# A change to a kernel

A Trainium2 kernel in raw Bass. Each change is traced through the code before it is run; then its result is given, and at the end why.

## The inputs

From the reference program:

~~~python
D_MODEL = 1024
BATCH = 1
SEQ = 1024
DEPTH = 1
DEC_BATCH = 8
DEC_SEQ = 16
PAST_LEN = 1024
CHUNK = 64
N_HEADS = 8
HEAD_DIM = 64
ATTN_W = N_HEADS * HEAD_DIM
N_IDX_HEADS = 8
IDX_DIM = 64
TOPK_MAX = 256
CONV_CH = 512
CONV_K = 31
FFN_HIDDEN = -(-8 * D_MODEL // (3 * 256)) * 256
NUM_BUCKETS = 32
MAX_DISTANCE = 128
Q_BLOCK = 128
EPS = 1e-6
NEG = -1e30
IN_SIZES = (ATTN_W, ATTN_W, ATTN_W, N_IDX_HEADS * IDX_DIM, IDX_DIM, N_IDX_HEADS, 2 * CONV_CH, D_MODEL, D_MODEL)
IN_COLS = 3 * ATTN_W + N_IDX_HEADS * IDX_DIM + IDX_DIM + N_IDX_HEADS + 2 * CONV_CH + 2 * D_MODEL
kernel_name = "hybrid_dsa_conformer_stream_step"
_drawn_inputs = setup_inputs
def setup_inputs(seed: int = 0) -> dict:
    key = jax.random.key(seed)
    ks = jax.random.split(key, 26)
    f32 = jnp.float32
    def nrm(k, shape, scale):
        return jax.random.normal(k, shape, f32) * scale
    def gain(k, shape):
        return 1.0 + 0.05 * jax.random.normal(k, shape, f32)
    return {
        "x_prompt": nrm(ks[0], (BATCH, SEQ, D_MODEL), 1.0),
        "x_sample": nrm(ks[1], (DEC_BATCH, DEC_SEQ, D_MODEL), 1.0),
        "cache_k": nrm(ks[2], (DEPTH, DEC_BATCH, PAST_LEN, N_HEADS, HEAD_DIM), 1.0),
        "cache_v": nrm(ks[3], (DEPTH, DEC_BATCH, PAST_LEN, N_HEADS, HEAD_DIM), 1.0),
        "cache_idx_k": nrm(ks[4], (DEPTH, DEC_BATCH, PAST_LEN, IDX_DIM), 1.0),
        "state_conv": nrm(ks[5], (DEPTH, DEC_BATCH, CONV_K - 1, CONV_CH), 0.5),
        "rel_bias": nrm(ks[6], (NUM_BUCKETS, N_HEADS), 0.5),
        "norm_mix_g": gain(ks[7], (DEPTH, D_MODEL)),
        "w_in": nrm(ks[8], (DEPTH, D_MODEL, IN_COLS), D_MODEL ** -0.5),
        "q_norm_g": gain(ks[9], (DEPTH, HEAD_DIM)),
        "k_norm_g": gain(ks[10], (DEPTH, HEAD_DIM)),
        "idx_k_norm_g": gain(ks[11], (DEPTH, IDX_DIM)),
        "conv_dw_w": nrm(ks[12], (DEPTH, CONV_K, 1, CONV_CH), CONV_K ** -0.5),
        "conv_dw_b": nrm(ks[13], (DEPTH, CONV_CH), 0.02),
        "conv_ln_g": gain(ks[14], (DEPTH, CONV_CH)),
        "conv_ln_b": nrm(ks[15], (DEPTH, CONV_CH), 0.02),
        "w_conv_out": nrm(ks[16], (DEPTH, CONV_CH, D_MODEL), CONV_CH ** -0.5),
        "w_attn_out": nrm(ks[17], (DEPTH, ATTN_W, D_MODEL), ATTN_W ** -0.5),
        "w_out": nrm(ks[18], (DEPTH, D_MODEL, D_MODEL), D_MODEL ** -0.5),
        "norm_ffn_g": gain(ks[19], (DEPTH, D_MODEL)),
        "w_ffn_gate": nrm(ks[20], (DEPTH, D_MODEL, FFN_HIDDEN), D_MODEL ** -0.5),
        "w_ffn_up": nrm(ks[21], (DEPTH, D_MODEL, FFN_HIDDEN), D_MODEL ** -0.5),
        "w_ffn_down": nrm(ks[22], (DEPTH, FFN_HIDDEN, D_MODEL), FFN_HIDDEN ** -0.5),
    }
def setup_inputs(seed=0):
    import zlib
    import numpy as np
    out = dict(_drawn_inputs(seed))
    spreads = {}
    factors = {'q_norm_g': 8.0, 'conv_dw_b': 4.082, 'conv_ln_g': 2.869, 'conv_ln_b': 7.909}
    for name, (base, spread) in spreads.items():
        noise = np.random.default_rng([zlib.crc32(name.encode()), seed]).standard_normal(out[name].shape)
        drawn = base * np.exp(spread * noise) if base else spread * noise
        out[name] = __import__('jax').numpy.asarray(drawn.astype(out[name].dtype))
    for name, factor in factors.items():
        out[name] = (out[name] * factor).astype(out[name].dtype)
    return out
~~~

## The kernel

This version passes the check below. Parts that the changes do not touch are left out, as marked.

~~~python
import math
from contextlib import ExitStack
import itertools
import numpy as np
import concourse.bass as bass
from concourse import mybir
F32 = mybir.dt.float32
F32R = mybir.dt.float32r
I32 = mybir.dt.int32
U16 = mybir.dt.uint16
U8 = mybir.dt.uint8
ALU = mybir.AluOpType
ACT = mybir.ActivationFunctionType
AX = mybir.AxisListType
P = 128
D = 1024
NP = 1024
NS, QS = 8, 16
PAST = 1024
NTOK = NP + NS * QS
NT = NTOK // P
PB = NP // P
G = 384
NG = NTOK // G
H, HD = 8, 64
HP = H // 2
AW = H * HD
CH = 512
CT = CH // P
CK = 31
HIST = CK - 1
# ... lines 32 to 39 left out
LS = PAST + NS * QS
# ... lines 41 to 44 left out
UP = HIST + NP
US = HIST + QS
NSEL = PB - 1
UW = UP + NS * US
SLAB = 53184
CONVO = 17088
# ... lines 51 to 65 left out
class Chain:
    def __init__(self, eng, sem):
        self.eng, self.sem, self.n, self.base, self.i, self.per = eng, sem, 0, 0, None, 0
    def add(self, ins):
        ins.then_inc(self.sem, 1)
        self.n += 1
    def loop(self, i, per):
        self.base, self.n, self.i, self.per = self.base + self.n, 0, i, per
# ... lines 74 to 76 left out
    def wait(self, but=0):
        at = self.base + self.n - but
        self.eng.wait_ge(self.sem, at if self.i is None else self.i * self.per + at)
    def link(self, ins):
        self.add(ins)
        self.wait()
def build(nc, A, O):
    with ExitStack() as ctx:
        sbuf0 = -(-nc.sbuf_base // 32) * 32
        ps = ctx.enter_context(nc.psum_tensor("ps", [P, 8 * 512], F32))
        def sem(name):
            return ctx.enter_context(nc.semaphore(name))
        at = [0]
        bufs = [0]
        def take(n, off=None):
            if off is None:
                off = at[0]
                at[0] += n
            return place(n, off, F32)
# ... lines 96 to 101 left out
        def bank(b, n=512, w=1):
            return ps[:, 512 * b:512 * (b + w - 1) + n]
# ... lines 104 to 113 left out
        delta = take(QS)
# ... lines 115 to 119 left out
        iwS = small[:, 64:72]
# ... lines 121 to 138 left out
        hT = take(KD * NTOK).rearrange("p (t k c) -> p t k c", t=NT, k=KD)
# ... lines 140 to 144 left out
        scoreS = take(LS)
        uT = take(CT * UW).rearrange("p (j t) -> p j t", j=CT)
        o_w = at[0]
        iqT = take(HP * NTOK, o_q).rearrange("p (c t) -> p c t", c=HP)
        wiq = take(KD * IDXC, o_k).rearrange("p (k c) -> p k c", k=KD)
        xb = take(3 * D, o_w).rearrange("p (s d) -> p s d", s=3)
        hb = take(3 * D, o_w + 3 * D).rearrange("p (s d) -> p s d", s=3)
        o = o_w + 6 * D
        ikcT = take(4 * PAST, o_w + 8 * PAST).rearrange("p (s t) -> p s t", s=4)
        o += 6 * PAST
        ikT = take(NTOK, o)
        o += NTOK
        rl = take(2 * LS, o_w + CONVO + NTOK).rearrange("p (s t) -> p s t", s=2)
# ... lines 158 to 174 stand in the diff
        o = o_gmix + 3 * LS // 4
        thr = place(NSEL, o, I32)
        flip = place(NSEL, o + 8, I32)
        cnt = take(NSEL, o + 16)
        rest = take(NSEL, o + 24)
# ... lines 180 to 182 left out
        assert NSEL <= 8 and o + 50 <= o_gmix + D
        signs = place(LS, o_gmix + LS // 2, U8)
        thrf = thr.bitcast(F32)
        hhi = take_r(KD * NTOK, o_w).rearrange("p (t k c) -> p t k c", t=NT, k=KD)
        hlo = take_r(KD * NTOK, o_h).rearrange("p (t k c) -> p t k c", t=NT, k=KD)
# ... lines 188 to 212 left out
        NLOG = (PB - 2) * H
# ... lines 214 to 329 left out
        def S(name):
            if name not in s:
                s[name] = sem(name)
            return s[name]
        block = ctx.enter_context(nc.Block())
        def tok(t, n=P):
            return bass.ds(t * n, n)
# ... lines 337 to 339 left out
        before = {10: 0, 13: 1, 16: 2, 19: 3, 22: 4, 25: 5, 27: 6, 29: 7}
# ... lines 341 to 364 left out
        def step(i, kind):
# ... lines 366 to 374 left out
        NSIGN = 2
        signed = list(enumerate(select))[NSEL - NSIGN:]
        def qkv_bank(q):
            f, t = divmod(q, NT)
# ... lines 379 to 385 left out
            return 7 * c + at + 1 if m == 0 else 14 * m + 2 * at + c + 1
        def activated(i, what, c):
            at = ("22", "11", "12", "21").index(what)
            return 4 * c + at + 1 if i == 0 else 8 * i + 2 * at + c + 1
        def multiplied(i, what, c):
# ... lines 391 to 396 stand in the diff
        @block.sync
        def _(sp):
            def const(dst, src):
                sp.dma_start(dst, src).then_inc(S("const_in"), 16)
            sp.dma_start(ident, A["ident"]).then_inc(S("first_in"), 16)
            sp.dma_start(gmix, A["norm_mix_g"].partition_broadcast(P)).then_inc(S("first_in"), 16)
            for j in range(3):
                sp.dma_start(xb[:, j], A["x"][tok(j), :]).then_inc(S(f"x_in{j}"), 16)
# ... lines 405 to 411 left out
            const(delta, A["delta"])
# ... lines 413 to 418 left out
                const(st[0:120, c], A["state"][120 * c:120 * c + 120, :])
            with sp.Fori(1, NG) as i:
                for j in range(3):
                    sp.wait_ge(S("h_made"), i * 3 + j - 2)
                    sp.dma_start(xb[:, j], A["x"][tok(i * 3 + j), :]).then_inc(S(f"x_in{j}"), 16)
# ... lines 424 to 431 stand in the diff
            sp.dma_start(A["iw_scr"], iwN[:, NT - 1]).then_inc(S("iw_out"), 16)
            sp.wait_ge(S("iw_out"), 16)
            for h in range(H):
# ... lines 435 to 454 stand in the diff
            for m in range(4, 12):
                sp.wait_ge(S("col_done"), NG * (m - 3))
                col_in(m // 4, m % 4)
            so = O["conv_sample"].rearrange("(s t) c -> s t c", s=NS)
            sp.dma_start(so[:, 0:HIST - QS], A["state"].rearrange("(s t) c -> s t c", s=NS)[:, QS:HIST])\
                .then_inc(S("out_state"), 16)
            sp.wait_ge(S("uo_made"), 2)
            sp.dma_start(so[:, HIST - QS:HIST], uo).then_inc(S("out_state"), 16)
            sp.dma_start(O["conv_prompt"], ut[0:HIST]).then_inc(S("out_state"), 16)
            for t in range(12, NCOL):
                sp.wait_ge(S("col_done"), NG * (t - 3))
                col_in(t // 4, t % 4)
                if t == NCOL - 4:
                    sp.wait_ge(S("mask_made"), 1)
                    sp.dma_start(A["mask_scr"], scoreS).then_inc(S("mask_out"), 16)
            sp.wait_ge(S("col_done"), NG * NCOL)
# ... lines 471 to 490 left out
            for h in range(H):
                r = slice(h * QS, (h + 1) * QS)
                sp.dma_start(biasS[r, PAST - P:PAST], skewed(h)[0:QS, 0:P]).then_inc(S("near_in"), 16)
# ... lines 494 to 510 left out
            def mask_in(st_):
                if st_ >= 2:
                    sp.wait_ge(S("biased"), unit_s[st_ - 2] + 1)
                sp.dma_start(maskS[st_ % 2], A["mask_scr"][st_ * QS:(st_ + 1) * QS].unsqueeze(0)
                             .to_broadcast([H, QS, LS])).then_inc(S(f"maskS_in{st_ % 2}"), 16)
# ... lines 516 to 557 left out
            for t in range(2):
                sp.dma_start(xs[:, t], A["x"][tok(t), :]).then_inc(S(f"x_in{t}"), 16)
# ... lines 560 to 585 left out
            def down_in(n):
# ... lines 587 to 593 left out
                sp.dma_start(fraw[n % 4], f_scr[ct][:, tok(g, G)]).then_inc(S(f"tile_in{n % 4}"), 16)
# ... lines 595 to 606 left out
            def y_out(g):
                for tt in range(3):
                    sp.wait_ge(S("y_made"), g * 6 + tt * 2 + 2)
                    sp.dma_start(O["y"][tok(g * 3 + tt), :], ys[:, tt]).then_inc(S(f"y_out{tt}"), 16)
# ... lines 611 to 617 left out
            sp.wait_ge(S("ik_out"), 16)
# ... lines 619 to 623 left out
        def _(pe):
            mm = nc.tensor.matmul
# ... lines 626 to 630 left out
            def turn_h(i):
                for j in range(3):
                    pe.wait_ge(S("h_made"), i * 3 + j + 1)
                    if i:
                        pe.wait_ge(S("hT_made"), (i * 3 + j - 2) * 2)
                        pe.wait_ge(S("h_high"), x_high(i - 1, j))
# ... lines 637 to 640 left out
            def indexer(i):
                for p, c in enumerate(blocks):
                    if not (i == 0 and p < 2):
                        pe.wait_ge(S("iq_made"), i * NIB + p - 1)
                    if p == 0:
                        pe.wait_ge(S("h_split"), 3 * i + NIQ + 3 if i else 3 + 1)
                    dst = bank(6 + (i * NIB + p) % 2, G) if c < HP else bank(6 + (i * NIB + p) % 2, G)[0:72]
                    for k in range(KD):
                        if i == 0 and p == 1:
                            pe.wait_ge(S("h_split"), 3 + 1 + k + 1)
# ... lines 651 to 657 left out
                    if p == 1 and i + 1 == NG:
                        pe.wait_ge(S("iq_made"), i * NIB + 1)
                        pe.wait_ge(S("hT_made"), 2 * NT)
                        pe.wait_ge(S("h_high"), x_high(i, 2))
# ... lines 662 to 664 left out
                        l.then_inc(S("ik_turned"), 1)
            turn_h(0)
            pe.wait_ge(S("wiq_in"), 64)
            mm(bank(7, RN)[0:H], relb[0:NB], onehot[0:NB]).then_inc(S("bias_done"), 1)
# ... lines 669 to 672 left out
            for c in range(2):
                for j in range(CT):
                    l = nc.tensor.transpose(bank(c)[:, j * P:j * P + 120], st[0:120, c, j * P:(j + 1) * P],
                                            ident[0:120, 0:120])
            l.then_inc(S("state_turned"), 1)
            pe.wait_ge(S("iq_made"), NG * NIB)
            pe.wait_ge(S("ikn_made"), 2)
            for t in range(NT):
# ... lines 681 to 737 stand in the diff
            for j in range(CT):
                nc.tensor.transpose(bank(6)[:, j * P:(j + 1) * P], us[:, j], ident)
            for j in range(CT):
                l = nc.tensor.transpose(bank(7)[0:HIST, j * P:(j + 1) * P], uT[:, j, NP:NP + HIST], ident)
            l.then_inc(S("u_turned"), 1)
            for m in range(2, 4):
                columns(2, m)
            with pe.Fori(3, NCOL // 4) as i:
                for m in range(4):
                    columns(i, m)
            pe.wait_ge(S("col_evac"), NG * NCOL)
# ... lines 749 to 785 left out
            def layer_sums(k, c):
                if k == 0:
                    pe.wait_ge(S("conv_made"), CT)
                    if c:
                        pe.wait_ge(S("d_made"), CT * c)
                else:
# ... lines 792 to 794 left out
                    else:
                        pe.wait_ge(S("d_made"), CT * NG)
# ... lines 797 to 802 left out
            def logits(i, p):
                b, c = pairs[p]
                L = (b + 1) * P
# ... lines 806 to 839 left out
            def weighted(i, p):
# ... lines 841 to 844 left out
                if step(i - 2, "sample") is not None:
                    pe.wait_ge(S("pT_made"), unit_s[step(i - 2, "sample")] + 1)
# ... lines 847 to 985 left out
        def _(act):
# ... lines 987 to 993 left out
            def turned_h(i):
                for j in range(3):
                    act.wait_ge(S("h_turned"), i * 3 + j + 1)
                    for c in range(2):
                        ac(hT[:, i * 3 + j:i * 3 + j + 1, 4 * c:4 * c + 4],
                           bank(2 * j + c).rearrange("p (o k t) -> p o k t", o=1, k=4), ACT.Copy).then_inc(S("hT_made"), 1)
                    if i >= 2:
                        act.wait_ge(S("iq_done"), (i - 1) * (HP + 1))
                    ac(xhi[i % 2][:, j], bank(2 * j, w=2).rearrange("p (k t) -> p k t", k=KD), ACT.Copy)\
                        .then_inc(S("h_high"), 1)
            def weights_high():
                act.wait_ge(S("wiq_in"), 64)
                ac(wikwhi, wikw, ACT.Copy).then_inc(S("h_high"), 1)
                for k in range(KD):
                    ac(wiqhi[:, k], wiq[:, k], ACT.Copy).then_inc(S("h_high"), 1)
# ... lines 1009 to 1011 left out
            for i in range(NG):
                if i + 1 < NG:
                    x_squares(i + 1)
                for p, c in enumerate(blocks):
# ... lines 1016 to 1020 left out
                    l.then_inc(S("iq_made"), 1)
                    if p == 1 and i + 1 < NG:
                        turned_h(i + 1)
                    if p == 1 and i + 1 == NG:
                        act.wait_ge(S("ik_turned"), 1)
                        ac(ikwN[:, 0:5], bank(2, 360).rearrange("p (t c) -> p t c", c=72), ACT.Copy)\
                            .then_inc(S("ikwN_made"), 1)
                        ac(ikwN[:, 5:9], bank(3, 288).rearrange("p (t c) -> p t c", c=72), ACT.Copy)\
                            .then_inc(S("ikwN_made"), 1)
            act.wait_ge(S("state_turned"), 1)
            for c in range(2):
                ac(uT[:, :, UP:].rearrange("p j (s t) -> p j s t", s=NS)[:, :, 4 * c:4 * c + 4, 0:HIST],
                   bank(c).rearrange("p (j t) -> p j t", j=CT)[:, :, 0:120].rearrange("p j (s t) -> p j s t", s=4),
                   ACT.Copy).then_inc(S("state_made"), 1)
            act.wait_ge(S("ik_turned"), 2)
# ... lines 1036 to 1073 stand in the diff
                    ac(signs[:, 0:L], sc, ACT.Sign, scale=-1.0, bias=thrf[:, n:n + 1], accum_out=cnt[:, n:n + 1])\
                        .then_inc(S("signs_made"), 1)
            def columns(t, glu):
                i, m = divmod(t, 4)
                e = m % 2
                if glu and t >= 2:
# ... lines 1080 to 1088 stand in the diff
                        l = ac(gb[:, e, tok(c, G)], bank(3 * (1 - e) + c, G), ACT.Sigmoid)
                    l.then_inc(S("col_evac"), 1)
                if not glu:
                    act.wait_ge(S("col_evac"), (t + 1) * NG)
                    act.dma_start(A["gate_scr"][bass.ds(t - NGLU, 1)].rearrange("o p t -> p (o t)"), gb[:, e])\
                        .then_inc(S(f"rows_out{e}"), 16)
            def qkv_high(f):
                act.wait_ge(S(f"wqkv_in{f % 2}"), 16 * (f // 2 + 1))
                ac(wqhi[f], wraw_[f], ACT.Copy).then_inc(S("qkv_high"), 1)
            for t in range(NCOL):
                columns(t, t < NGLU)
                if t == NGLU + 1:
                    act.wait_ge(S("u_turned"), 1)
                    ac(uo, bank(6), ACT.Copy).then_inc(S("uo_made"), 1)
                    ac(ut[0:HIST], bank(7)[0:HIST], ACT.Copy).then_inc(S("uo_made"), 1)
# ... lines 1104 to 1127 left out
            def turned(q):
                f, t = divmod(q, NT)
                act.wait_ge(S("qk_turned"), q + 1)
                if f < 2:
                    act.dma_start(O["k"][tok(t), HW * f:HW * f + HW], qn[:, q % 3]).then_inc(S(f"k_out{q % 3}"), 16)
                dst = (kT if f < 2 else qT)[:, 2 * (f % 2):2 * (f % 2) + 2, tok(t)]
                src = bank(4 + q % 3, HW).rearrange("p (c t) -> p c t", c=2)
                if f < 2:
                    ac(dst, src, ACT.Copy).then_inc(S("turn_made"), 1)
                else:
                    ac(dst, src, ACT.Copy, scale=qg).then_inc(S("turn_made"), 1)
            def values(t):
                act.wait_ge(S("qkv_done"), 5 * NT + t + 1)
                ac(vN[:, t, 0:HW], qkv_bank(4 * NT + t), ACT.Copy).then_inc(S("vN_low"), 1)
                ac(vN[:, t, HW:AW], qkv_bank(5 * NT + t), ACT.Copy).then_inc(S("vN_made"), 1)
                act.wait_ge(S("vN_low"), t + 1)
                act.wait_ge(S("vN_made"), t + 1)
                act.dma_start(O["v"][tok(t), :], vN[:, t]).then_inc(S(f"v_out{t % 3}"), 16)
            act.wait_ge(S("mask_made"), NSEL)
# ... lines 1147 to 1160 left out
            def layer_norm(k, c):
                if k == 0:
                    act.wait_ge(S("d_made"), CT * (c + 1))
                    if c >= 2:
                        act.wait_ge(S("sqsum_done"), c - 1)
                    ac(sqc[:, c % 2], cT[:, :, tok(c, G)], ACT.Square).then_inc(S("sq_made"), 1)
                else:
                    act.wait_ge(S("mask_out"), 16)
                    act.wait_ge(S("sqsum_done"), c + 1)
                    ac(std[:, tok(c, G)], bank(6, G), ACT.Copy).then_inc(S("std_made"), 1)
# ... lines 1171 to 1306 left out
            def first_product(m, c):
# ... lines 1308 to 1313 left out
                ac(p1t[c] if m % 2 else hidden_block(0, c, 0), bank(4 * c, TH), ACT.Copy).then_inc(S("p1_made"), 1)
# ... lines 1315 to 1351 left out
            for n in range(NG * FT):
# ... lines 1353 to 1359 left out
                ac(fhi[n % 4], fraw[n % 4], ACT.Copy).then_inc(S("w_high"), 1)
                ac(wdhi[n % 4], wdraw[n % 4], ACT.Copy).then_inc(S("w_high"), 1)
        @block.vector
        def _(dve):
            ve = nc.vector
            def low(lo, x, hi):
                return ve.tensor_tensor(lo, x, hi.bitcast(F32), ALU.subtract)
# ... lines 1367 to 1375 left out
            def x_low(i):
                for j in range(3):
                    dve.wait_ge(S("h_high"), x_high(i, j))
                    low(xlo[i % 2][:, j], hT[:, i * 3 + j], xhi[i % 2][:, j]).then_inc(S("h_split"), 1)
# ... lines 1380 to 1383 left out
            ve.tensor_scalar(brow[0:H], bank(7, RN)[0:H], bfar[0:H], None, ALU.subtract).then_inc(S("brow_made"), 1)
            dve.wait_ge(S("h_high"), 3 + 1)
            low(wikwlo, wikw, wikwhi).then_inc(S("h_split"), 1)
            for k in range(KD):
                dve.wait_ge(S("h_high"), 3 + 1 + k + 1)
                low(wiqlo[:, k], wiq[:, k], wiqhi[:, k]).then_inc(S("h_split"), 1)
# ... lines 1390 to 1393 left out
            ve.tensor_scalar(iwN, ikwN[:, :, HD:72], ISC, None, ALU.mult).then_inc(S("iw_made"), 1)
            ch.link(ve.tensor_tensor(ikn[:, :, 0:HD], ikwN[:, :, 0:HD], ikwN[:, :, 0:HD], ALU.mult))
            ve.tensor_reduce(ssq[:, 0:NT], ikn[:, :, 0:HD], AX.X, ALU.add).then_inc(S("ssik_made"), 1)
            dve.wait_ge(S("rik_made"), 1)
            ch.link(ve.tensor_tensor(ikwN[:, :, 0:HD], ikwN[:, :, 0:HD],
                                     rsq[:, 0:NT].unsqueeze(2).to_broadcast([P, NT, HD]), ALU.mult))
            for c in range(2):
                ve.tensor_tensor(ikn[:, :, 64 * c:64 * c + 64], ikwN[:, :, 0:HD],
                                 ikg.unsqueeze(1).to_broadcast([P, NT, HD]), ALU.mult).then_inc(S("ikn_made"), 1)
            dve.wait_ge(S("iq_done"), NG * NIB)
            ch.add(ve.memset(uT[:, :, 0:HIST], 0.0))
            n = 0
            dve.wait_ge(S("iw_made"), 1)
            for b in range(2, PB):
                L = (b + 1) * P
                if b == 4:
# ... lines 1410 to 1416 stand in the diff
                    w = iwN[:, b, h:h + 1]
                    if h == 0:
                        l = ve.tensor_scalar(score[b], rl[:, n % 2, 0:L], w, None, ALU.mult)
                    else:
                        dve.wait_ge(S("term_added"), n)
# ... lines 1422 to 1430 stand in the diff
                        ch.wait(1)
                    ch.add(ve.tensor_scalar(hits[j % 2][:, 0:L], sc, thrf[:, n:n + 1], None, op, ALU.add,
                                            accum_out=cnt[:, n:n + 1]))
                ch.wait()
            tiles = list(enumerate(select))
# ... lines 1436 to 1442 stand in the diff
                count(ALU.is_ge, tiles[own])
                value = -1.0 if bit == 31 else float(1 << bit)
                ch.add(ve.tensor_scalar(flip[:, own], cnt[:, own], float(TOPK), value, ALU.is_lt, ALU.mult))
                dve.wait_ge(S("signs_made"), NSIGN * (32 - bit))
                ch.link(ve.tensor_tensor(diff, cnt[:, other], kvec, ALU.subtract))
                ch.link(ve.tensor_scalar(flip[:, other], diff, 0.0, value, ALU.is_gt, ALU.mult))
# ... lines 1449 to 1455 left out
            dve.wait_ge(S("u_made"), 2 * CT)
# ... lines 1457 to 1467 left out
            for i, n in enumerate([NSEL - 1] + list(range(NSEL - 1))):
                sc, L = select[n]
# ... lines 1470 to 1476 left out
                ve.scalar_tensor_tensor(sc, hit[:, 0:L], NEG, sc, ALU.mult, ALU.add).then_inc(S("mask_made"), 1)
            dve.wait_ge(S("u_turned"), 1)
            dve.wait_ge(S("u_made"), 2 * CT)
            dve.wait_ge(S("mask_out"), 16)
            def conv_tap(j, d):
# ... lines 1482 to 1488 left out
                ch.wait()
# ... lines 1490 to 1493 left out
            def qkv_low(f):
                dve.wait_ge(S("qkv_high"), f + 1)
                low(wqlo[f], wraw_[f], wqhi[f]).then_inc(S("qkv_split"), 1)
# ... lines 1497 to 1510 left out
            def less_mean(c):
                dve.wait_ge(S("csum_done"), c + 1)
                for j in range(CT):
                    ve.scalar_tensor_tensor(cT[:, j, tok(c, G)], bank(6, G), -1.0 / CH, cT[:, j, tok(c, G)],
                                            ALU.mult, ALU.add).then_inc(S("d_made"), 1)
            def over_std(j):
# ... lines 1517 to 1519 left out
                else:
                    ve.tensor_tensor(cT[:, j - NG], cT[:, j - NG], std, ALU.mult).then_inc(S("dn_made"), 1)
            def normalize(unit):
# ... lines 1523 to 1526 left out
                ve.tensor_scalar(p, p, rc[:, e:e + 1], None, ALU.mult).then_inc(S("p_made"), 1)
            def bias_max(dst, src, add, e, start):
                return ve.tensor_tensor_reduce(dst, src, add, -1.0, start, ALU.add, ALU.min, nmx[:, e:e + 1])
            def diagonal(st_):
# ... lines 1531 to 1535 left out
                for par in range(2):
                    r = slice(64 * par, 64 * par + 64)
                    t = slice(NP + st_ * QS, NP + (st_ + 1) * QS)
                    ve.tensor_copy(q[r, :, QS * par:QS * par + QS], qT[r, :, t]).then_inc(S("qbd_made"), 1)
            def biased(unit):
                kind, n, u = unit
                dve.wait_ge(S("qk_done"), u + 1)
                if kind == "sample":
                    if n:
                        dve.wait_ge(S("p_turned"), unit_s[n - 1] + 1)
                    else:
                        dve.wait_ge(S("dn_made"), CT)
# ... lines 1548 to 1551 left out
                e, L = n % 4, (b + 1) * P
# ... lines 1553 to 1826 left out
            for n in range(NG * FT):
                dve.wait_ge(S("w_high"), NPROD * NMAT + 2 * n + 1)
                low(flo[n % 4], fraw[n % 4], fhi[n % 4]).then_inc(S("w_split"), 1)
                dve.wait_ge(S("w_high"), NPROD * NMAT + 2 * n + 2)
                low(wdlo[n % 4], wdraw[n % 4], wdhi[n % 4]).then_inc(S("w_split"), 1)
# ... lines 1832 to 1835 left out
        def _(pool):
            gp = nc.gpsimd
# ... lines 1838 to 1843 left out
            ch.wait()
            def norm_group(i):
                for j in range(3):
                    pool.wait_ge(S("ss_made"), i * 3 + j + 1)
                    ch.link(gp.tensor_tensor(ms[:, j:j + 1], ss[:, j:j + 1], per_d, ALU.mult))
                    ch.link(gp.tensor_tensor(ms[:, j:j + 1], ms[:, j:j + 1], epsc, ALU.add))
                    gp.tensor_tensor(rstd[:, j:j + 1], ms[:, j:j + 1], mhalf[:, 0:1], ALU.pow)\
# ... lines 1851 to 1853 left out
                ch.loop(i - 1, 6)
                norm_group(i)
            ch.done(NG - 1)
            pool.wait_ge(S("const_in"), 16 * NCONST)
            ch.link(gp.tensor_scalar(qg, qg, HD ** -0.5, 0.0, ALU.mult, ALU.add))
# ... lines 1859 to 1877 stand in the diff
                if t < NGLU and t % 2:
                    j = t // 2
                    pool.wait_ge(S("col_evac"), NG * (t + 1))
                    a, b = (v.rearrange("p c t -> p (c t)") for v in (acopy, sigb))
                    gp.tensor_tensor(uT[:, j, HIST:UP], a[:, 0:NP], b[:, 0:NP], ALU.mult).then_inc(S("u_made"), 1)
                    gp.tensor_tensor(uSamp[:, j, :, HIST:US], a[:, NP:NTOK].rearrange("p (s q) -> p s q", s=NS),
                                     b[:, NP:NTOK].rearrange("p (s q) -> p s q", s=NS), ALU.mult)\
                        .then_inc(S("u_made"), 1)
                if t == NGLU - 1:
                    pool.wait_ge(S("u_made"), 2 * CT)
                    for j in range(CT):
                        l = gp.tensor_copy(us[:, j].rearrange("p (s q) -> p s q", s=NS), uSamp[:, j, :, HIST:US])
                    l.then_inc(S("us_made"), 1)
            def inverse_norm(q):
# ... lines 1892 to 1896 left out
                gp.tensor_tensor(rsq[:, r], msq[:, r], mhalf[:, 0:4], ALU.pow).then_inc(S("rsq_made"), 1)
            def gain(q):
# ... lines 1899 to 1903 left out
                gp.tensor_tensor(qn[:, q % 3], raw[:, q % 3], kg[:, HW * f:HW * f + HW],
                                 ALU.mult).then_inc(S("qn_made"), 1)
# ... lines 1906 to 1911 left out
            pool.wait_ge(S("near_in"), 16 * 3 * H)
            for i in range(len(steps)):
                if step(i, "prompt") is not None:
                    for n in (2 * step(i, "prompt"), 2 * step(i, "prompt") + 1):
# ... lines 1916 to 1918 left out
                        if b < 2:
                            ch.link(gp.tensor_copy(nb[n % 2], near[:, h]))
                            gp.memset(nb[n % 2][0:CHUNK, 2 * P - CHUNK:2 * P], NEG).then_inc(S("nb_made"), 1)
# ... lines 1922 to 1925 left out
                if step(i + 2, "sample") is not None:
                    st_ = step(i + 2, "sample")
                    pool.wait_ge(S(f"maskS_in{st_ % 2}"), 16 * (st_ // 2 + 1))
                    gp.tensor_tensor(maskS[st_ % 2], maskS[st_ % 2], biasS, ALU.add).then_inc(S("maskS_made"), 1)
# ... lines 1930 to 1940 left out
            def hidden_product(i, c, which):
# ... lines 1942 to 1947 left out
                gp.tensor_tensor(b, b, x, ALU.mult).then_inc(S("fp_made"), 1)
# ... lines 1949 to 1952 left out
def layouts(i):
# ... lines 1954 to 1961 left out
    out = {
        "x": cat(i["x_prompt"][0], i["x_sample"].reshape(-1, D)),
        "ident": np.eye(P, dtype=np.float32),
        "delta": con(np.tile(np.eye(QS, dtype=np.float32), (H, 1))),
# ... lines 1966 to 2000 left out
    A = {k[3:]: nc.dram_tensor(k, v.shape, mybir.dt.from_np(v.dtype), kind="ExternalInput").ap()
         for k, v in arrays.items()}
# ... lines 2003 to 2012 left out
~~~

## The check

Each version is built for the chip and then run in the instruction-level simulator with its race detector on. The run must end, and the outputs must be finite and agree with the reference within bounds. A version can fail by a data race, a semaphore race, a deadlock, NaN or inf, wrong values, a read of memory that it has not written, or a refusal by the build. The simulator fills memory that was never written with NaN and refuses most reads of bytes that still belong to an earlier tile.

## Change 1, to the kernel above

~~~diff
--- before.py
+++ after.py
@@ -158,17 +158,20 @@
         ikwN = take(NT * 72, o_w + 3 * LS).rearrange("p (t c) -> p t c", t=NT)
         ikn = take(NT * P, o_w + 3 * LS + NT * 72).rearrange("p (t c) -> p t c", t=NT)
         assert 3 * LS + NT * 72 + NT * P <= 6 * D
-        iqS = take(H * P, o).rearrange("p (s h q) -> p s h q", s=NS, h=H)
+        iqS = take(H * P // 2, o).rearrange("p (r h q) -> p r h q", r=NS // 2, h=H)
         o += H * P
         o_wikw = o
         wikw = take(KD * 72, o).rearrange("p (k c) -> p k c", k=KD)
         o += KD * 72
-        SW = take(NS * P, o).rearrange("p (s t) -> p s t", s=NS)
+        SW = take(NS * 2 * QS, o).rearrange("p (s t) -> p s t", s=NS)
         o += NS * P
+        o_st = o
         st = take(2 * CH, o).rearrange("p (s c) -> p s c", s=2)
         o += 2 * CH
         ikwT = take(NTOK, o)
+        rlN = take(NS * P, o).rearrange("p (s t) -> p s t", s=NS)
         o += NTOK
+        rlS = [uT[:, j, HIST:UP] for j in range(CT)] + [take(PAST, o_w + PAST * j) for j in range(3)] + [take(PAST, o_st)]
         hits = [place(LS, o_gmix + LS // 4 * e, U8) for e in range(2)]
         hit = hits[0]
         upto = place(LS, o_gmix + LS // 4, U16)
@@ -391,6 +394,17 @@
             return 8 * i + 2 * ("22", "11", "12", "21").index(what) + c + 1
         NTERM = {1: 0, 5: 1, 6: 2, 4: 3, 7: 4, 2: 0, 3: 0}
         WTERM = {1: 0, 5: 1, 6: 2, 7: 3, 3: 4, 2: 0, 4: 0}
+        sampled = {p: (p, NS) if p == NS - 1 else (p,) for p in range(NS)}
+        NSU = NS + 1
+        CORDER = (1, 2, 0)
+        def score_bank(b, p, e):
+            return bank(2 * (p % 2) + e) if b < 4 else bank(2 * (2 * (p % 2) + e), w=2)
+        def sample_terms(u, e):
+            if u == NS:
+                return rlN[:, 4 * e:4 * e + 4].rearrange("p s t -> p (s t)")
+            return rlS[4 * e + u // 2][:, 512 * (u % 2):512 * (u % 2) + 512]
+        def sample_bank(u, e):
+            return bank(4 + 2 * (u % 2) + e)
         def x_high(i, j):
             return j + 1 if i == 0 else 3 * i + NIQ + j + 1
         NXH = 3 * NG + NIQ
@@ -424,8 +438,15 @@
             sp.wait_ge(S("brow_made"), 1)
             sp.dma_start(A["bias_scr"], brow[0:H].unsqueeze(1).to_broadcast([H, P, RN])).then_inc(S("bias_out"), 16)
             sp.wait_ge(S("iq_done"), 2 * (HP + 1))
-            for st_ in range(4):
-                sp.dma_start(ikcT[0:HD, st_], A["cache_ik"][st_]).then_inc(S(f"ikc_in{st_}"), 16)
+            for st_ in range(NS):
+                e, r = divmod(st_, NS // 2)
+                sp.dma_start(ikcT[64 * e:64 * e + 64, r], A["cache_ik"][st_]).then_inc(S("ikc_in"), 16)
+            sp.wait_ge(S("iq_made"), NG * (HP + 1))
+            for h in range(H):
+                for e in range(2):
+                    sp.dma_start(iqS[64 * e:64 * e + 64, :, h],
+                                 iqT[64 * (h % 2):64 * (h % 2) + 64, h // 2, NP + 64 * e:NP + 64 * e + 64]
+                                 .rearrange("p (r q) -> p r q", q=QS)).then_inc(S("iqs_in"), 16)
             sp.wait_ge(S("ikn_made"), 2)
             sp.dma_start(O["ik"].rearrange("(t p) d -> p t d", p=P), ikn[:, :, 0:HD]).then_inc(S("ik_out"), 16)
             sp.wait_ge(S("iw_made"), 1)
@@ -435,20 +456,13 @@
                 sp.dma_start(iwS[h * QS:(h + 1) * QS, :],
                              A["iw_scr"].rearrange("(s q) h -> h q s", q=QS)[h],
                              allow_slow_non_contiguous=True).then_inc(S("iws_in"), 16)
-            sp.wait_ge(S("iq_made"), NG * (HP + 1))
-            for h in range(H):
-                sp.dma_start(iqS[0:HD, :, h], iqT[64 * (h % 2):64 * (h % 2) + 64, h // 2, NP:NTOK]
-                             .rearrange("p (s q) -> p s q", s=NS)).then_inc(S("iqs_in"), 16)
             sp.wait_ge(S("iq_done"), NG * (HP + 1))
             def col_in(i, m):
                 sp.dma_start(wcol[:, m], A["w_cols"][bass.ds(i * 4 + m, 1)].rearrange("o p k c -> p (o k) c"))\
                     .then_inc(S(f"tile_in{m}"), 16)
             for m in range(4):
                 col_in(0, m)
-            for st_ in range(4, NS):
-                sp.wait_ge(S("logit_done"), NLOG + st_ - 3)
-                sp.dma_start(ikcT[0:HD, st_ - 4], A["cache_ik"][st_]).then_inc(S(f"ikc_in{st_ - 4}"), 16)
-            sp.wait_ge(S("heads_summed"), NS)
+            sp.wait_ge(S("heads_summed"), 1)
             def qkv_in(f):
                 sp.dma_start(wraw_[f], A["w_qkv"][f // 2][:, :, HW * (f % 2):HW * (f % 2) + HW]).then_inc(S(f"wqkv_in{f % 2}"), 16)
             qkv_in(0)
@@ -681,57 +695,70 @@
                 l = nc.tensor.transpose(bank(2, w=3)[:, t * P:(t + 1) * P], ikn[:, t], ident)
             l.then_inc(S("ik_turned"), 1)
             pe.wait_ge(S("ikT_made"), 3)
-            n = 0
-            for b in range(2, PB):
+            def sample_logits(u):
+                if u == 0:
+                    pe.wait_ge(S("iqs_in"), 16 * 2 * H)
+                    pe.wait_ge(S("ikc_in"), 16 * NS)
+                if u >= 2:
+                    pe.wait_ge(S("sample_relu"), u - 1)
+                    pe.wait_ge(S("sample_max"), u - 1)
+                if u < NS:
+                    r, k0 = u // 2, 512 * (u % 2)
+                    for e in range(2):
+                        h = slice(64 * e, 64 * e + 64)
+                        mm(sample_bank(u, e), iqS[h, r], ikcT[h, r, k0:k0 + 512]).then_inc(S("sample_done"), 1)
+                else:
+                    for r in range(NS // 2):
+                        for e in range(2):
+                            h = slice(64 * e, 64 * e + 64)
+                            l = mm(sample_bank(u, e)[:, r * P:(r + 1) * P], iqS[h, r], ikT[h, NP:NTOK])
+                            if r == NS // 2 - 1:
+                                l.then_inc(S("sample_done"), 1)
+            for p in range(NLOG // 2):
+                b, c = 2 + p // HP, p % HP
                 L = (b + 1) * P
-                for c in range(HP):
-                    if n >= 4:
-                        pe.wait_ge(S("relu_done"), n - 2)
-                    for o0 in range(0, L, 512):
-                        w = min(512, L - o0)
-                        for e in range(2):
-                            r = slice(64 * e, 64 * e + 64)
-                            l = mm(bank(2 * ((n + e) % 4), w=2)[:, o0:o0 + w], iqT[r, c, tok(b)], ikT[r, o0:o0 + w])
-                            if o0 + w == L:
-                                l.then_inc(S("logit_done"), 1)
-                    n += 2
-            pe.wait_ge(S("relu_done"), n)
-            pe.wait_ge(S("iqs_in"), 16 * H)
+                if p >= 2:
+                    pe.wait_ge(S("relu_done"), 2 * p if b == 4 and c == 0 else 2 * p - 2)
+                if b == 4 and c == 1:
+                    pe.wait_ge(S("sample_relu"), NSU)
+                    pe.wait_ge(S("sample_max"), NSU)
+                for o0 in range(0, L, 512):
+                    w = min(512, L - o0)
+                    for e in range(2):
+                        r = slice(64 * e, 64 * e + 64)
+                        l = mm(score_bank(b, p, e)[:, o0:o0 + w], iqT[r, c, tok(b)], ikT[r, o0:o0 + w])
+                        if o0 + w == L:
+                            l.then_inc(S("logit_done"), 1)
+                for u in sampled.get(p, ()):
+                    sample_logits(u)
+            pe.wait_ge(S("relu_done"), NLOG - 2)
             pe.wait_ge(S("sw_made"), NS)
-            def sum_heads(st_):
-                pe.wait_ge(S("relu_done"), n + st_ + 1)
-                for o0, w in ((0, 512), (512, 512), (1024, 128)):
-                    l = mm(bank(5, w=3)[:, o0:o0 + w], SW[:, st_], rl[:, st_ % 2, o0:o0 + w],
-                           start=st_ == 0, stop=st_ == NS - 1)
-                l.then_inc(S("heads_summed"), 1)
-            for st_ in range(NS):
-                pe.wait_ge(S(f"ikc_in{st_ % 4}"), 16 * (st_ // 4 + 1))
-                if st_:
-                    pe.wait_ge(S("relu_done"), n + st_)
-                q = iqS[0:HD, st_]
-                for o0 in (0, 512):
-                    mm(bank(2, w=3)[:, o0:o0 + 512], q, ikcT[0:HD, st_ % 4, o0:o0 + 512])
-                mm(bank(4, P), q, ikT[0:HD, NP:NTOK]).then_inc(S("logit_done"), 1)
-                if st_:
-                    sum_heads(st_ - 1)
-            sum_heads(NS - 1)
-            pe.wait_ge(S("scoreS_copied"), 1)
+            for o0, w in ((0, 512), (512, 512), (PAST, P)):
+                for r in range(2):
+                    for g in range(NS // 2):
+                        st_ = 2 * g + r
+                        terms = rlS[st_][:, o0:o0 + w] if o0 < PAST else rlN[:, st_]
+                        l = mm(bank(0, w=3)[32 * g:32 * g + 32, o0:o0 + w], SW[:, st_], terms, start=r == 0, stop=r == 1)
+            l.then_inc(S("heads_summed"), 1)
             pe.wait_ge(S("state_made"), 2)
+            pe.wait_ge(S("relu_done"), NLOG)
             def columns(i, m, first=False):
                 t = i * 4 + m
                 pe.wait_ge(S("col_split"), t + 1)
-                for c in range(NG):
-                    if first and m < 2:
-                        pe.wait_ge(S("h_split"), NXH + c + 1)
+                for j, c in enumerate(CORDER):
+                    if first and m == 0:
+                        pe.wait_ge(S("h_split"), NXH + j + 1)
+                    elif first and m == 1:
+                        pe.wait_ge(S("scoreS_copied"), 1)
                     else:
-                        pe.wait_ge(S("col_evac"), (t - 2) * NG + c + 1)
+                        pe.wait_ge(S("col_evac"), (t - 2) * NG + j + 1)
                     for k in range(KD):
                         l = mm3(bank(3 * (1 - m % 2) + c, G).rearrange("p (t c) -> p t c", c=P),
                                 wcolhi[:, m, k], wcollo[:, m, k],
                                 hhi[:, 3 * c:3 * c + 3, k], hlo[:, 3 * c:3 * c + 3, k], k == 0, k == KD - 1)
                     l.then_inc(S("col_done"), 1)
             for t in range(NGLU):
-                columns(t // 4, t % 4, t < 4)
+                columns(t // 4, t % 4, t < 2)
             for m in range(2):
                 columns(2, m)
             pe.wait_ge(S("us_made"), 1)
@@ -1036,38 +1063,36 @@
             for c in range(3):
                 w = min(512, NTOK - 512 * c)
                 ac(ikT[:, 512 * c:512 * c + w], bank(2 + c, w), ACT.Copy).then_inc(S("ikT_made"), 1)
-            n = 0
             act.wait_ge(S("bias_out"), 16)
-            for b in range(2, PB):
-                for h in range(H):
-                    act.wait_ge(S("logit_done"), n + 1)
-                    if n >= 2:
-                        act.wait_ge(S("term_added"), n - 1)
-                    ac(rl[:, n % 2, 0:(b + 1) * P], bank(2 * (n % 4), w=2)[:, 0:(b + 1) * P], ACT.Relu)\
-                        .then_inc(S("relu_done"), 1)
-                    n += 1
+            for n in range(NLOG):
+                p, e = divmod(n, 2)
+                b = 2 + p // HP
+                act.wait_ge(S("logit_done"), n + 1)
+                if n >= 2:
+                    act.wait_ge(S("term_added"), n - 1)
+                ac(rl[:, n % 2, 0:(b + 1) * P], score_bank(b, p, e)[:, 0:(b + 1) * P], ACT.Relu)\
+                    .then_inc(S("relu_done"), 1)
+                for u in sampled.get(p, ()) if e else ():
+                    act.wait_ge(S("sample_done"), 2 * u + 1)
+                    ac(sample_terms(u, 0), sample_bank(u, 0), ACT.Relu).then_inc(S("sample_relu"), 1)
+                    act.wait_ge(S("sample_done"), 2 * u + 2)
+                    ac(sample_terms(u, 1), sample_bank(u, 1), ACT.Relu).then_inc(S("sample_max"), 1)
             def col_high(i, m):
                 act.wait_ge(S(f"tile_in{m}"), i * 16 + 16)
                 ac(wcolhi[:, m], wcol[:, m], ACT.Copy).then_inc(S("col_high"), 1)
-            act.wait_ge(S("term_added"), n)
-            act.wait_ge(S("iqs_in"), 16 * H)
+            act.wait_ge(S("iqs_in"), 16 * 2 * H)
             for m in range(3):
                 col_high(0, m)
-            for st_ in range(NS):
-                act.wait_ge(S("logit_done"), n + st_ + 1)
-                if st_ >= 2:
-                    act.wait_ge(S("heads_summed"), st_ - 1)
-                ac(rl[:, st_ % 2], bank(2, w=3, n=128), ACT.Relu).then_inc(S("relu_done"), 1)
-                c = st_ - (NS - NG)
-                if c >= 0:
-                    ac(hhi[:, 3 * c:3 * c + 3], hT[:, 3 * c:3 * c + 3], ACT.Copy).then_inc(S("h_high"), 1)
-            act.wait_ge(S("heads_summed"), NS)
-            ac(scoreS, bank(5, w=3, n=P), ACT.Copy).then_inc(S("scoreS_copied"), 1)
+            act.wait_ge(S("heads_summed"), 1)
+            ac(scoreS, bank(0, w=3, n=P), ACT.Copy).then_inc(S("scoreS_copied"), 1)
+            ac(hhi[:, 0:3], hT[:, 0:3], ACT.Copy).then_inc(S("h_high"), 1)
             def sign_step(g):
                 step = g - g // 6
                 if g % 6 == 5 or step >= 32:
                     return
                 act.wait_ge(S("thr_made"), step + 1)
+                if step == 0:
+                    act.wait_ge(S("score_done"), NSEL)
                 for j, (n, (sc, L)) in enumerate(signed):
                     if step or j:
                         act.wait_ge(S("signs_made"), NSIGN * step + j)
@@ -1080,9 +1105,9 @@
                     act.wait_ge(S("u_made"), 2 * (t // 2))
                 if not glu and t >= NGLU + 2:
                     act.wait_ge(S(f"rows_out{e}"), (i * 2 + m // 2 - NGLU // 2) * 16)
-                for c in range(NG):
-                    sign_step(t * NG + c)
-                    act.wait_ge(S("col_done"), t * NG + c + 1)
+                for j, c in enumerate(CORDER):
+                    sign_step(t * NG + j)
+                    act.wait_ge(S("col_done"), t * NG + j + 1)
                     if glu:
                         l = ac((acopy if e else sigb)[:, c], bank(3 * (1 - e) + c, G), ACT.Copy if e else ACT.Sigmoid)
                     else:
@@ -1410,7 +1435,7 @@
                     dve.wait_ge(S("iws_in"), 16 * H)
                     ch.wait()
                     for st_ in range(NS):
-                        ve.tensor_scalar(SW[:, st_, st_ * QS:(st_ + 1) * QS], delta, iwS[:, st_:st_ + 1], None, ALU.mult)\
+                        ve.tensor_scalar(SW[:, st_, QS * (st_ % 2):QS * (st_ % 2) + QS], delta, iwS[:, st_:st_ + 1], None, ALU.mult)\
                             .then_inc(S("sw_made"), 1)
                 for h in range(H):
                     dve.wait_ge(S("relu_done"), n + 1)
@@ -1422,9 +1447,6 @@
                         l = ve.scalar_tensor_tensor(score[b], rl[:, n % 2, 0:L], w, score[b], ALU.mult, ALU.add)
                     l.then_inc(S("term_added"), 1)
                     n += 1
-            for c in range(NG):
-                dve.wait_ge(S("h_high"), NXH + c + 1)
-                low(hlo[:, 3 * c:3 * c + 3], hT[:, 3 * c:3 * c + 3], hhi[:, 3 * c:3 * c + 3]).then_inc(S("h_split"), 1)
             def count(op, tiles):
                 for j, (n, (sc, L)) in enumerate(tiles):
                     if j >= 2:
@@ -1436,7 +1458,7 @@
             own, other = slice(0, NSEL - NSIGN), slice(NSEL - NSIGN, NSEL)
             for j, (n, (sc, L)) in enumerate(signed):
                 ch.add(ve.memset(kvec[:, j:j + 1], float(L - 2 * TOPK)))
-            dve.wait_ge(S("score_done"), NSEL)
+            dve.wait_ge(S("score_done"), NSEL - NSIGN)
             ve.memset(thr, 0).then_inc(S("thr_made"), 1)
             dve.wait_ge(S("thr_made"), 1)
             for bit in range(31, -1, -1):
@@ -1859,19 +1881,35 @@
             pool.wait_ge(S("ssik_made"), 1)
             ch.link(gp.tensor_scalar(msq[:, 0:NT], ssq[:, 0:NT], 1.0 / HD, EPS, ALU.mult, ALU.add))
             gp.tensor_tensor(rsq[:, 0:NT], msq[:, 0:NT], mhalf[:, 0:NT], ALU.pow).then_inc(S("rik_made"), 1)
+            def low(lo, x, hi):
+                return gp.tensor_tensor(lo, x, hi.bitcast(F32), ALU.subtract)
+            pool.wait_ge(S("ik_out"), 16)
+            pool.wait_ge(S("ik_turned"), 2)
+            for c in CORDER[:2]:
+                if c == 2:
+                    pool.wait_ge(S("sample_done"), 4)
+                for t in range(3 * c, 3 * c + 3):
+                    ch.add(gp.tensor_copy(hhi[:, t], hT[:, t]))
+                for t in range(3 * c, 3 * c + 3):
+                    ch.wait(2 if t == 3 * c else 0)
+                    l = low(hlo[:, t], hT[:, t], hhi[:, t])
+                    if t < 3 * c + 2:
+                        ch.add(l)
+                l.then_inc(S("h_split"), 1)
             for b in range(2, PB):
                 L = (b + 1) * P
                 pool.wait_ge(S("term_added"), H * (b - 1))
                 gp.memset(score[b][0:CHUNK, L - CHUNK:L], NEG).then_inc(S("score_done"), 1)
-            def low(lo, x, hi):
-                return gp.tensor_tensor(lo, x, hi.bitcast(F32), ALU.subtract)
             def col_low(t):
                 pool.wait_ge(S("col_high"), t + 1)
                 low(wcollo[:, t % 4], wcol[:, t % 4], wcolhi[:, t % 4]).then_inc(S("col_split"), 1)
-            for m in range(3):
-                col_low(m)
+            col_low(0)
             pool.wait_ge(S("scoreS_copied"), 1)
             gp.tensor_tensor(scoreS[:, PAST:LS], scoreS[:, PAST:LS], newneg, ALU.add).then_inc(S("score_done"), 1)
+            pool.wait_ge(S("h_high"), NXH + 1)
+            low(hlo[:, 0:3], hT[:, 0:3], hhi[:, 0:3]).then_inc(S("h_split"), 1)
+            for m in range(1, 3):
+                col_low(m)
             pool.wait_ge(S("state_made"), 2)
             for t in range(NCOL - 3):
                 col_low(t + 3)
~~~

### Trace

1. Hunks in order.
- Layout: `iqS` halves to 512 columns over 128 partitions; `SW` becomes [P,8,32]; new `rlS` (four `uT` rows, `o_w`+0..3072, `o_st`) and `rlN` over `ikwT`.
- Helpers: `sampled`, `CORDER`, `score_bank`, `sample_terms`, `sample_bank`.
- sync: eight `ikc_in` loads at once, sixteen `iqs_in` copies, `heads_summed` target 1.
- PE: sample logits interleaved with prompt pairs; one final head sum in quadrants; `columns` order and waits.
- ACT: interleaved Relus, earlier `col_high`, one `hhi` copy, `score_done` wait in `sign_step`.
- DVE: `SW` index, `hlo` work removed, `score_done` target 5.
- Pool: `hhi` copies and `hlo` for groups 1 and 2, then group 0's `hlo`.

2. Addresses relative to `o_w`, in floats. `ikcT` 8192..12288. `ikT` 12288..13440. `iqS` 13440..13952. `wikw` 14464..15040. `SW` 15040..15296. `st` 16064..17088. `ikwT` 17088..18240, `rlN` 17088..18112. `rl` starts at 17088+1152=18240 and ends at 20544. Does `rlN` run into `rl`? It ends 128 short of it. `rlS[4..6]` are 0..3072, below `ikwN` at 3456.

3. Sample operands. `st_`=5 gives e=1, r=1: keys land in `ikcT[64:128, 1]`. The query copy for e=1 takes columns NP+64..NP+128, and r=1 is NP+80, which is sample 5. Destination `iqS[64:128, :, h]` is [64,4,16], as the source is. `ikT` carries both halves, since `ikn` has two copies. The counts match: 16 DMAs give 256 = `16 * 2 * H`, and 8 give 128 = `16 * NS`. Both waits take the full total, so shared semaphores are not read midway.

4. May `iqS` be written before `ikn_made`? The copy waits `iq_made` 15, the last evacuation, so the indexer matmuls have ended; the later ikw work uses `ikwT` and `ikn`, elsewhere. The `ikcT` loads keep their wait `iq_done` 10.

5. PSUM, prompt pairs. p=0..7 have L of 384 or 512: one bank each, 0,1 for even p and 2,3 for odd. p=2 waits `relu_done` 2, which frees p=0. p=8 uses two-bank outputs 0-1 and 2-3 and waits `relu_done` 16: every earlier pair. p=9 uses banks 4..7 and waits `sample_relu` 9 and `sample_max` 9, all nine units. p=10 waits 18, freeing p=8. First use of banks 0,1 follows the state transposes: ACT's `state_made` copies precede `ikT_made` in its FIFO, and PE waits `ikT_made` 3.

6. PSUM, samples. u=0 uses banks 4,5; u=1 uses 6,7; u=2 waits both counters at 1. u=8 is issued with u=7 at p=7, reuses banks 4,5, and waits 7, that is u=6 drained. e=0 and e=1 never share a bank, so row tiles stay apart as the Trainium skill's PSUM page asks.

7. Could PE and ACT lock? At p=7 ACT's order is Relu 14, Relu 15, u=7, u=8. PE's u=8 needs u=6, which ACT drained after Relu 13. Then p=8 needs Relu 15, whose `term_added` 14 comes from DVE. DVE at b=4 waits `iws_in`; sync reaches that after `ik_out`, `iw_made` and `iw_out`, none of which needs logits. No cycle.

8. Term destinations. `sample_terms(u,e)` for u=5, e=1 is `rlS[6][:, 512:1024]`, sample 6 second half. u=8 fills `rlN` four samples per side, matching `r * P`. Overwriting `st` comes after its transposes, ahead in PE order of the logits ACT waits for. `uT` HIST:UP is 1024 wide; Pool's later `u` product waits `col_evac`, behind `heads_summed`.

9. Head sum. Output partitions 32g.., `SW[:, st_]` with st_=2g+r occupies columns 16*(st_%2), so sample 5 lands on 32*2+16=80=5*16. `start` at r=0 and accumulation at r=1: does quadrant g+1's start clear quadrant g's bits? The Trainium skill's PSUM page states that clearing is per bank and per 32-partition quadrant, so no. Start partitions 0/32/64/96 are legal column tiles. The banks are 0..2; `relu_done` 46 covers p=22, the last user of 0..3, while p=23 sits in 4..7. The zero fill of `SW` lies in omitted lines before the `iws_in` wait.

10. `hhi` tile t is 1024t..1024(t+1). Group 1, 3072..6144, covers `ikwN` and `ikn`. Readers are the transposes (`ik_turned` 2), the output DMA (`ik_out` 16), and DVE, finished before `ikn_made` 2, which PE waited for. Group 2 reaches 9216, covering `ikcT[:,0]`; its readers are u=0 and u=1, both sides, and Pool waits `sample_done` 4. Group 0 covers `rlS[4..6]`; ACT waits `heads_summed`.

11. Pool copy-then-subtract: three copies added, `ch.wait(2)` requires the first, later ones `ch.wait(0)`. If `hlo` lies on `hT` (`o_h` is not printed), this is still element-for-element safe, and no later tile's `hT` is touched early. `hT` was written before `ik_turned`, since PE waits `hT_made` 2*NT.

12. `h_split` now has DVE then Pool as incrementers. Could Pool's stand in for DVE's? PE's last group waits 3*2+NIQ+3 = NXH, and Pool waits `ik_turned` 2 after it. Then Pool gives NXH+1, +2, +3 for groups 1, 2, 0, and `columns` with m=0 waits `NXH + j + 1` in `CORDER`. `h_high` gains one, matching Pool's NXH+1.

13. `columns`: t=0 banks 3,4,5 after `relu_done` 48; t=1 banks 0,1,2 after `scoreS_copied`; t=2 waits `col_evac` j+1, and ACT evacuates in the same `CORDER`. Consistent.

14. `score_done`: Pool issues six memsets, then the `scoreS` add, seven in all. DVE's five own tiles need 5 (if `select` runs b=2..7 then scoreS); ACT's `step == 0` waits 7. Pool reaches 7 through `col_low(0)` and `scoreS_copied`, both fed by ACT before its first `sign_step`. No lock.

15. Removed wait `term_added` n before `col_high`. It protected `rl` from the sample Relus, which no longer write it. `iqs_in` stays and ACT has seen `logit_done` 48, so query readers are finished. `qkv_in` now starts on `heads_summed` 1, which no longer implies `term_added` 48; `wraw_` on top of `rl` would race. Its offset is not printed, nor are those of `iwN` and `newneg`, so no finding can rest there.

16. No printed line yields a fault. The riskiest new access is Pool's early write of `hhi[:, 8]` over `ikcT[:, 0]`, closed by `pool.wait_ge(S("sample_done"), 4)`. Residual risk is an unseen overlay with `rl`, `iwN` or `newneg`, which would be a data race. The forecast is a pass.

Verdict before the run: it passes the check (chance of passing: 74 in 100).

### Result

The version passed the check. It also gave the right result on a Trainium2 chip.

## Why change 1 passed

A near version failed with a data race:

~~~text
PsumBankConflict: PSUM bank conflict (core 0): PE WRITE(ps) and the earlier PE WRITE(ps) both use PSUM bank 1, partitions 0-31, and nothing orders them: the earlier instruction is PE instruction #484 and engine PE is only synchronized with PE instructions through #481. PSUM collision: two Tensor Engine matmuls from different row tiles (stationary operands at SBUF partitions 0 and 64, tiling mode 64x128) write the same PSUM bank quadrant (partitions 0-127 and 0-127) without ordering. The PE array runs different row tiles of one tiling mode concurrently; on trn2 this is NRT error 1004 (PSUM_COLLISION) at 4 or more fp32 columns per matmul and silently wrong sums at 1-2 columns.
[cut]
~~~

From that version to this one (the hunks that bear on the fault; 3 others are left out):

~~~diff
--- before.py
+++ after.py
@@ -395,21 +395,15 @@
         NTERM = {1: 0, 5: 1, 6: 2, 4: 3, 7: 4, 2: 0, 3: 0}
         WTERM = {1: 0, 5: 1, 6: 2, 7: 3, 3: 4, 2: 0, 4: 0}
-        sampled = {2: 0, 4: 1, 6: 2, 7: 3, 9: 4, 10: 5, 12: 6, 13: 7, 15: 8}
+        sampled = {p: (p, NS) if p == NS - 1 else (p,) for p in range(NS)}
         NSU = NS + 1
         CORDER = (1, 2, 0)
         def score_bank(b, p, e):
-            L, o = (b + 1) * P, 1536 * (p % 2)
-            if b >= 6:
-                o = 1024 * (2 * (p % 2) + e)
-            elif e == 0:
-                o += 1024 if L <= 512 else 1536 - L
-            return ps[:, o:o + L]
-        def score_pieces(b):
-            L = (b + 1) * P
-            if L <= 512:
-                return [(0, 0, L), (1, 0, L)]
-            if b < 6:
-                return [(0, 0, L - 512), (1, 0, 512), (0, L - 512, L), (1, 512, L)]
-            return [(0, 0, 512), (1, 0, 512), (0, 512, L), (1, 512, L)]
+            return bank(2 * (p % 2) + e) if b < 4 else bank(2 * (2 * (p % 2) + e), w=2)
+        def sample_terms(u, e):
+            if u == NS:
+                return rlN[:, 4 * e:4 * e + 4].rearrange("p s t -> p (s t)")
+            return rlS[4 * e + u // 2][:, 512 * (u % 2):512 * (u % 2) + 512]
+        def sample_bank(u, e):
+            return bank(4 + 2 * (u % 2) + e)
         def x_high(i, j):
             return j + 1 if i == 0 else 3 * i + NIQ + j + 1
@@ -706,16 +700,17 @@
                     pe.wait_ge(S("iqs_in"), 16 * 2 * H)
                     pe.wait_ge(S("ikc_in"), 16 * NS)
-                else:
-                    pe.wait_ge(S("sample_relu"), 2 * u)
+                if u >= 2:
+                    pe.wait_ge(S("sample_relu"), u - 1)
+                    pe.wait_ge(S("sample_max"), u - 1)
                 if u < NS:
                     r, k0 = u // 2, 512 * (u % 2)
                     for e in range(2):
                         h = slice(64 * e, 64 * e + 64)
-                        mm(bank(6 + e), iqS[h, r], ikcT[h, r, k0:k0 + 512]).then_inc(S("sample_done"), 1)
+                        mm(sample_bank(u, e), iqS[h, r], ikcT[h, r, k0:k0 + 512]).then_inc(S("sample_done"), 1)
                 else:
                     for r in range(NS // 2):
                         for e in range(2):
                             h = slice(64 * e, 64 * e + 64)
-                            l = mm(bank(6 + e)[:, r * P:(r + 1) * P], iqS[h, r], ikT[h, NP:NTOK])
+                            l = mm(sample_bank(u, e)[:, r * P:(r + 1) * P], iqS[h, r], ikT[h, NP:NTOK])
                             if r == NS // 2 - 1:
                                 l.then_inc(S("sample_done"), 1)
@@ -723,18 +718,19 @@
                 b, c = 2 + p // HP, p % HP
                 L = (b + 1) * P
-                if p == 4 * HP:
-                    pe.wait_ge(S("relu_done"), 2 * p)
-                    pe.wait_ge(S("sample_relu"), 2 * NSU)
-                elif p >= 2:
-                    pe.wait_ge(S("relu_done"), 2 * p - 2)
-                for e, o0, o1 in score_pieces(b):
-                    r = slice(64 * e, 64 * e + 64)
-                    l = mm(score_bank(b, p, e)[:, o0:o1], iqT[r, c, tok(b)], ikT[r, o0:o1])
-                    if o1 == L:
-                        l.then_inc(S("logit_done"), 1)
-                if p in sampled:
-                    sample_logits(sampled[p])
+                if p >= 2:
+                    pe.wait_ge(S("relu_done"), 2 * p if b == 4 and c == 0 else 2 * p - 2)
+                if b == 4 and c == 1:
+                    pe.wait_ge(S("sample_relu"), NSU)
+                    pe.wait_ge(S("sample_max"), NSU)
+                for o0 in range(0, L, 512):
+                    w = min(512, L - o0)
+                    for e in range(2):
+                        r = slice(64 * e, 64 * e + 64)
+                        l = mm(score_bank(b, p, e)[:, o0:o0 + w], iqT[r, c, tok(b)], ikT[r, o0:o0 + w])
+                        if o0 + w == L:
+                            l.then_inc(S("logit_done"), 1)
+                for u in sampled.get(p, ()):
+                    sample_logits(u)
             pe.wait_ge(S("relu_done"), NLOG - 2)
-            pe.wait_ge(S("sample_relu"), 2 * NSU)
             pe.wait_ge(S("sw_made"), NS)
             for o0, w in ((0, 512), (512, 512), (PAST, P)):
~~~

The easiest break was the prompt matmuls. For each pair, e=0 and e=1 read `iqT[r, c, tok(b)]` at SBUF partitions 0 and 64, which are different row tiles, and nothing waits between them. They are safe only if no bank is shared.

`score_bank` ensures that. For `b < 4`, L is 384 or 512 and each e has one bank, `bank(2 * (p % 2) + e)`. From b=4, `bank(2 * (2 * (p % 2) + e), w=2)` gives each e two whole banks.

The near version packed b=4 and b=5 into three banks. At b=4, p=8, L=640: e=0 occupied columns 896 to 1536 and e=1 columns 0 to 640. Bank 1 then held e=0's piece `(0, 0, L - 512)` and e=1's `(1, 512, L)`, with no wait between. At b=5 the two pieces fill bank 1 side by side. The message names bank 1, PE against PE, and row tiles 0 and 64. It does not name the source lines, so this pair is the likely one.

Disjoint columns do not help. The Trainium skill's PSUM page and the message agree that two row tiles may not write one bank quadrant concurrently. Sample logits meet the same rule through `bank(4 + 2 * (u % 2) + e)`.

The trace in hindsight. The forecast was right. Steps 5 and 6 decided it. Step 5 gives the prompt pairs separate banks for each e, and puts p=8 on 0-1 and 2-3. Step 6 states the row-tile rule for the samples; step 5 never names that rule for the prompts, though its bank list satisfies it. Steps 11, 14 and 15 touched left-out lines: the place of `hlo`, the order of `select`, and the offsets of `wraw_`, `iwN` and `newneg`. The pass, with its race detector, settles for the simulator that the earlier `qkv_in` does not race with `rl`; the layout itself stays unprinted. The right result on the chip agrees.

To carry over. When PSUM outputs of matmuls on different row tiles are repacked, compute each piece's bank for every size; two row tiles of one tiling mode with nothing ordering them must never share a bank quadrant, even in disjoint columns.
